# A change to a kernel

A Trainium2 kernel in Tile for eight cores. Each change is traced through the code before it is run; then its result is given, and at the end why.

## The inputs

From the reference program:

~~~python
D_MODEL = 1024
BATCH = 1
SEQ = 256
DEPTH = 2
HEAD_DIM = 64
BLOCK_Q = 128
A_HEADS = 8
A_KV_HEADS = 2
A_WINDOW = 128
B_HEADS = 8
B_KV_HEADS = 2
CMP_LEN = 32
CMP_STRIDE = 16
CMP_HIDDEN = 256
SLC_BLOCK = 64
SLC_TOPN = 8
B_WINDOW = 256
N_ATT_HEADS = A_HEADS + B_HEADS
A_Q_W = A_HEADS * HEAD_DIM
A_KV_W = A_KV_HEADS * HEAD_DIM
B_Q_W = B_HEADS * HEAD_DIM
B_KV_W = B_KV_HEADS * HEAD_DIM
N_GATES = 3 * B_HEADS
IN_SPLITS = (A_Q_W, A_KV_W, A_KV_W, B_Q_W, B_KV_W, B_KV_W, B_KV_W, B_KV_W, B_KV_W, B_KV_W, N_GATES)
IN_PROJ_W = sum(IN_SPLITS)
ATT_W = N_ATT_HEADS * HEAD_DIM
GMLP_W = D_MODEL
GMLP_GROUPS = 8
GMLP_CHUNK = 128
D_FF = 2816
N_EXPERTS = 8
TOP_K = 2
D_FF_EXPERT = 3584
MOE_BLOCK = 256
DN_ALPHA = (2.0 * DEPTH) ** 0.25
DN_BETA = (8.0 * DEPTH) ** -0.25
LN_EPS = 1e-5
N_EVEN = (DEPTH + 1) // 2
N_ODD = DEPTH // 2
kernel_name = 'hybrid_swa_nsa_gmlp_moe_deepnorm'
~~~

The reference program's inputs, by name, type and shape, before any split over the cores:

~~~text
x: bfloat16 [1, 256, 1024]
att_w_in: bfloat16 [1, 1024, 2072]
att_sinks: bfloat16 [1, 8]
cmp_pe_k: bfloat16 [1, 32, 64]
cmp_wk1: bfloat16 [1, 2048, 256]
cmp_wk2: bfloat16 [1, 256, 64]
cmp_pe_v: bfloat16 [1, 32, 64]
cmp_wv1: bfloat16 [1, 2048, 256]
cmp_wv2: bfloat16 [1, 256, 64]
att_w_o: bfloat16 [1, 1024, 1024]
ffn_w_gate: bfloat16 [1, 1024, 2816]
ffn_w_up: bfloat16 [1, 1024, 2816]
ffn_w_down: bfloat16 [1, 2816, 1024]
gmlp_w_in: bfloat16 [1, 1024, 2048]
gmlp_ln_g: bfloat16 [1, 1024]
gmlp_ln_b: bfloat16 [1, 1024]
gmlp_w_s: bfloat16 [1, 8, 128, 128]
gmlp_b_s: bfloat16 [1, 8, 128]
gmlp_w_out: bfloat16 [1, 1024, 1024]
moe_w_router: bfloat16 [1, 1024, 8]
moe_w_gate: bfloat16 [1, 8, 1024, 3584]
moe_w_up: bfloat16 [1, 8, 1024, 3584]
moe_w_down: bfloat16 [1, 8, 3584, 1024]
ln_g: bfloat16 [2, 2, 1024]
ln_b: bfloat16 [2, 2, 1024]
~~~

## The kernel

This version passes the check below.

~~~python
import numpy as np
from concourse import mybir
import concourse.bass as bass
F32 = mybir.dt.float32
BF16 = mybir.dt.bfloat16
U32 = mybir.dt.uint32
ACT = mybir.ActivationFunctionType
ALU = mybir.AluOpType
AX = mybir.AxisListType
SYNC = mybir.DependencyInfo(mybir.DependencyClass.Sync, mybir.DependencyReason.DATA)
NOSYNC = mybir.DependencyInfo(mybir.DependencyClass.NoSync, mybir.DependencyReason.DATA)
GROUPS = [list(range(8))]
CORES = ("core_a", "core_b", "hbm")
ALPHA = float((2.0 * 2) ** 0.25)
EPS = 1e-5
BIG = 1e30
CAP = 96
def input_shard_spec():
    quarter = ("core_b", "hbm")
    return {
        "cmp_wk1": (None, None, quarter),
        "cmp_wv1": (None, None, quarter),
        "cmp_wk2": (None, quarter, None),
        "cmp_wv2": (None, quarter, None),
        "att_sinks": (None, CORES),
        "ffn_w_gate": (None, None, CORES),
        "ffn_w_up": (None, None, CORES),
        "ffn_w_down": (None, CORES, None),
        "gmlp_ln_g": (None, CORES),
        "gmlp_ln_b": (None, CORES),
        "gmlp_w_s": (None, CORES, None, None),
        "gmlp_b_s": (None, CORES, None),
        "gmlp_w_out": (None, CORES, None),
        "moe_w_gate": (None, CORES, None, None),
        "moe_w_up": (None, CORES, None, None),
        "moe_w_down": (None, CORES, None, None),
    }
def _tables():
    bf = mybir.dt.np(BF16) if hasattr(mybir.dt, "np") else None
    import ml_dtypes
    bf = ml_dtypes.bfloat16
    q = np.arange(128)[:, None]
    k = np.arange(128)[None, :]
    diag = np.where(k <= q, q - k, BIG)
    off_a = np.where(k > q, 128 + q - k, BIG)
    off_b = 128 + q - k
    w = np.arange(16)[None, :]
    cmps = []
    for j in range(2):
        d = (j * 128 + q) - (16 * w + 31)
        cmps.append(np.where((d >= 0) & (w < 15), d, BIG))
    dist = np.concatenate([off_a, diag, off_b, diag] + cmps, axis=1).astype(np.float32)
    ident = np.eye(128, dtype=np.float32)
    upper = (np.arange(128)[:, None] < np.arange(128)[None, :]).astype(np.float32)
    ones = np.ones((128, 128), np.float32)
    avg = np.full((128, 128), 1.0 / 1024, np.float32)
    iota = np.broadcast_to(np.arange(256, dtype=np.float32)[None, :], (128, 256))
    tril_t = (np.arange(128)[:, None] <= np.arange(128)[None, :]).astype(np.float32)
    cb = np.concatenate([ident, upper, ones, avg, iota, tril_t, dist], axis=1).astype(bf)
    n = np.arange(1, 17, dtype=np.float32)
    slopes = (2.0 ** (-8.0 * n / 16)).astype(np.float32)
    per_core = np.zeros((8, 128, 8), np.float32)
    t = np.arange(128)
    for c in range(8):
        per_core[c, :, 0] = -slopes[c]
        per_core[c, :, 1] = -slopes[8 + c]
        per_core[c, :, 2] = c
        per_core[c, :, 3] = (t >= 31)
        per_core[c, :, 4] = 1.0
        per_core[c, :, 5] = EPS
    return cb, per_core
def kernel(tc, ins, outs):
    nc = tc.nc
    out = outs[0]
    TE, VE, SE, GP, SP = nc.tensor, nc.vector, nc.scalar, nc.gpsimd, nc.sync
    cb_np, pc_np = _tables()
    cb_d = nc.inline_tensor(cb_np, name="cb_table")
    pc_d = nc.inline_tensor(pc_np, name="pc_table")
    NCB = cb_np.shape[1]
    pid = nc.partition_id()
    grp = pid // 4
    import contextlib
    stack = contextlib.ExitStack()
    perm = stack.enter_context(tc.tile_pool(name="perm", bufs=1))
    psum = stack.enter_context(tc.tile_pool(name="psum", bufs=1, space=bass.MemoryType.PSUM))
    xch = stack.enter_context(tc.tile_pool(name="xch", bufs=1))
    def T(pool, shape, dt, name, **kw):
        return pool.tile(shape, dt, name=name, tag=kw.pop("tag", name), **kw)
    def bank(name, shape=(128, 512), dt=F32, tag="b1", bufs=7):
        return psum.tile(list(shape), dt, name=name, tag=tag, bufs=bufs)
    cb = T(perm, [128, NCB], BF16, "cb")
    ident = cb[:, 0:128]
    upper = cb[:, 128:256]
    ones = cb[:, 256:384]
    avg = cb[:, 384:512]
    iota = cb[:, 512:768]
    trilT = cb[:, 768:896]
    dist0 = 896
    pc = T(perm, [128, 8], F32, "pc")
    nslA, nslB, pidf = pc[:, 0:1], pc[:, 1:2], pc[:, 2:3]
    epst = pc[:, 5:6]
    wg = T(perm, [128, 8, 3584], BF16, "wg")
    wu0 = T(perm, [128, 8, 2048], BF16, "wu0")
    early = tc.tile_pool(name="early", bufs=1)
    E = early.__enter__()
    fpool = tc.tile_pool(name="fpool", bufs=1, side="right")
    Fp = fpool.__enter__()
    x_sb = T(E, [128, 2, 1024], BF16, "x_sb")
    xin = ins["x"][0].rearrange("(j p) d -> p j d", j=2)
    SE.dma_start(out=cb[:, 0:256], in_=cb_d[:, 0:256])
    for j in range(2):
        SP.dma_start(out=x_sb[:, j], in_=xin[:, j])
    SE.dma_start(out=pc[:], in_=pc_d[bass.ds(pid, 1), :, :].rearrange("o p f -> p (o f)"))
    warm = T(perm, [128, 512], BF16, "warm")
    GP.memset(warm[:], 0.0)
    dmy = T(perm, [128, 2], F32, "dmy")
    SE.activation(dmy[:, 0:1], warm[:, 0:1], ACT.Exp)
    wps = psum.tile([128, 512], F32, name="wps", tag="wps", bufs=1)
    def warmup(n, after=None):
        for i in range(n):
            m = TE.matmul(wps[:], lhsT=warm[:, 0:128], rhs=warm[:], start=True, stop=True)
            if i == 0 and after is not None:
                tc.add_manual_dep(m.ins, after.ins.name, SYNC, reason="spread")
    warmup(10)
    vec = T(E, [66, 128], BF16, "vec")
    pev = T(E, [32, 128], BF16, "pev")
    GP.dma_start(out=pev[0:16], in_=ins["cmp_pe_k"][0].rearrange("(m two) h -> m (two h)", two=2))
    GP.dma_start(out=pev[16:32], in_=ins["cmp_pe_v"][0].rearrange("(m two) h -> m (two h)", two=2))
    sink = T(E, [128, 1], BF16, "sink")
    GP.dma_start(out=sink[:], in_=ins["att_sinks"][0:1, 0:1].to_broadcast([128, 1]))
    cw2 = T(E, [128, 64], BF16, "cw2")
    GP.dma_start(out=cw2[0:64], in_=ins["cmp_wk2"][0])
    GP.dma_start(out=cw2[64:128], in_=ins["cmp_wv2"][0])
    GP.dma_start(out=vec[0:32], in_=ins["ln_g"].rearrange("l i (c f) -> (l i c) f", f=128))
    GP.dma_start(out=vec[32:64], in_=ins["ln_b"].rearrange("l i (c f) -> (l i c) f", f=128))
    GP.dma_start(out=vec[64:65], in_=ins["gmlp_ln_g"][:, :])
    GP.dma_start(out=vec[65:66], in_=ins["gmlp_ln_b"][:, :])
    SE.dma_start(out=cb[:, 256:], in_=cb_d[:, 256:])
    w_in = T(E, [128, 8, 643], BF16, "w_in")
    wsrc = ins["att_w_in"][0].rearrange("(k p) n -> p k n", p=128)
    def wload(dst, src_off, width, dyn):
        SP.dma_start(out=w_in[:, :, dst : dst + width], in_=wsrc[:, :, bass.ds(dyn + src_off, width)])
    cw1 = T(E, [128, 2, 16, 64], BF16, "cw1")
    wload(0, 1408, 64, grp * 64)
    wload(64, 1280, 64, grp * 64)
    wload(128, 0, 64, pid * 64)
    wload(192, 768, 64, pid * 64)
    wload(256, 512, 64, grp * 64)
    wload(320, 1536, 64, grp * 64)
    wload(384, 1792, 64, grp * 64)
    SP.dma_start(out=cw1[:, 0], in_=ins["cmp_wk1"][0].rearrange("(m p) h -> p m h", p=128))
    SP.dma_start(out=cw1[:, 1], in_=ins["cmp_wv1"][0].rearrange("(m p) h -> p m h", p=128))
    wload(448, 640, 64, grp * 64)
    wload(512, 1664, 64, grp * 64)
    wload(576, 1920, 64, grp * 64)
    wload(640, 2048, 3, pid * 3)
    pf_prev = []
    pf_todo = []
    def pf(n, after=None):
        for i in range(min(n, len(pf_todo))):
            dst, src = pf_todo.pop(0)
            d = SP.dma_start(out=dst, in_=src)
            if pf_prev:
                tc.add_manual_dep(d.ins, pf_prev[-1].ins.name, NOSYNC, reason="load order")
            if i == 0 and after is not None:
                tc.add_manual_dep(d.ins, after.ins.name, SYNC, reason="keep the queue clear for the exchange")
            if len(pf_prev) >= 2:
                tc.add_manual_dep(d.ins, pf_prev[-2].ins.name, SYNC, reason="load window")
            pf_prev.append(d)
    mg = ins["moe_w_gate"][0, 0].rearrange("(k p) n -> p k n", p=128)
    mu = ins["moe_w_up"][0, 0].rearrange("(k p) n -> p k n", p=128)
    for f in range(14):
        sl = slice(f * 256, (f + 1) * 256)
        pf_todo.append((wg[:, :, sl], mg[:, :, sl]))
        if f < 8:
            pf_todo.append((wu0[:, :, sl], mu[:, :, sl]))
    wo = T(E, [128, 1024], BF16, "wo")
    fg = T(Fp, [128, 8, 352], BF16, "fg")
    fu = T(Fp, [128, 8, 352], BF16, "fu")
    fd = T(Fp, [128, 3, 1024], BF16, "fd")
    gw = T(Fp, [128, 8, 256], BF16, "gw")
    gwo = T(Fp, [128, 1024], BF16, "gwo")
    gsrc = ins["gmlp_w_in"][0].rearrange("(k p) n -> p k n", p=128)
    pf_todo[0:0] = [
        (wo[0:64], ins["att_w_o"][0, bass.ds(pid * 64, 64)]),
        (wo[64:128], ins["att_w_o"][0, bass.ds(pid * 64 + 512, 64)]),
        (fg[:], ins["ffn_w_gate"][0].rearrange("(k p) n -> p k n", p=128)),
        (fu[:], ins["ffn_w_up"][0].rearrange("(k p) n -> p k n", p=128)),
        (fd[:, 0:2], ins["ffn_w_down"][0, 0:256].rearrange("(k p) n -> p k n", p=128)),
        (fd[0:96, 2], ins["ffn_w_down"][0, 256:352]),
        (gw[:, :, 0:128], gsrc[:, :, bass.ds(pid * 128, 128)]),
        (gw[:, :, 128:256], gsrc[:, :, bass.ds(pid * 128 + 1024, 128)]),
        (gwo[:], ins["gmlp_w_out"][0]),
    ]
    pf(2)
    w_s = T(Fp, [128, 128], BF16, "w_s")
    SP.dma_start(out=w_s[:], in_=ins["gmlp_w_s"][0, 0])
    bs_row = T(Fp, [1, 128], BF16, "bs_row")
    SP.dma_start(out=bs_row[:], in_=ins["gmlp_b_s"][0])
    lb_row = T(Fp, [1, 128], BF16, "lb_row")
    SP.dma_start(out=lb_row[:], in_=ins["gmlp_ln_b"][:, :])
    wr = T(perm, [128, 8, 8], BF16, "wr")
    SP.dma_start(out=wr[:], in_=ins["moe_w_router"][0].rearrange("(k p) n -> p k n", p=128))
    order = tc.manual_schedule(engines={mybir.EngineType.PE, mybir.EngineType.DVE, mybir.EngineType.Activation})
    order.__enter__()
    def mm(o, l, r, start=True, stop=True, **kw):
        return TE.matmul(o, lhsT=l, rhs=r, start=start, stop=stop, **kw)
    xT = T(E, [128, 8, 2, 128], BF16, "xT")
    for j in range(2):
        tp = bank(f"xtp{j}", (128, 8, 128), BF16)
        for c in range(8):
            TE.transpose(tp[:, c], x_sb[:, j, c * 128 : (c + 1) * 128], ident)
        VE.tensor_copy(xT[:, 0:4, j], tp[:, 0:4])
        SE.copy(xT[:, 4:8, j], tp[:, 4:8])
    xTf = xT[:].rearrange("p c j t -> p c (j t)")
    pps = bank("pps", (128, 32), BF16)
    TE.transpose(pps[:], pev[:], ident[0:32, 0:32])
    peT = T(E, [128, 32], F32, "peT")
    VE.tensor_copy(peT[:], pps[:])
    peK, peV = peT[:, 0:16], peT[:, 16:32]
    biasA = T(E, [128, 256], F32, "biasA")
    biasB = T(E, [128, 288], F32, "biasB")
    VE.tensor_scalar(biasA[:], cb[:, dist0 : dist0 + 256], nslA, None, ALU.mult)
    VE.tensor_scalar(biasB[:], cb[:, dist0 + 256 : dist0 + 544], nslB, None, ALU.mult)
    pcv = [bank(f"pcv{h}", (128, 256)) for h in range(2)]
    for k in range(8):
        mm(pcv[0][:], w_in[:, k, 0:128], xTf[:, k], start=k == 0, stop=k == 7)
    for k in range(8):
        mm(pcv[1][0:64], w_in[:, k, 64:128], xTf[:, k], start=k == 0, stop=k == 7)
    for k in range(8):
        mm(pcv[1][64:128], w_in[:, k, 0:64], xTf[:, k], start=k == 0, stop=k == 7)
    pq = bank("pq", (128, 256))
    pk = bank("pk", (128, 256))
    for k in range(8):
        mm(pq[:], w_in[:, k, 128:256], xTf[:, k], start=k == 0, stop=k == 7)
    for k in range(8):
        mm(pk[:], w_in[:, k, 256:384], xTf[:, k], start=k == 0, stop=k == 7)
    qT = T(E, [128, 256], BF16, "qT")
    kT = T(E, [128, 256], BF16, "kT")
    SE.mul(qT[:], pq[:], 0.125)
    SE.copy(kT[:], pk[:])
    winK = T(E, [128, 16, 15], BF16, "winK")
    winV = T(E, [128, 16, 15], BF16, "winV")
    def windows(dst, pe, lo, hi):
        for h in range(2):
            rows = slice(0, 64) if h == 0 else slice(64, 128)
            src = lo if h == 0 else hi
            for half in range(2):
                v = src[:, 16 * half : 16 * half + 240].rearrange("p (w m two) -> p m w two", w=15, two=2)[:, :, :, h]
                VE.tensor_tensor(
                    dst[rows, half * 8 : half * 8 + 8],
                    v,
                    pe[rows, half * 8 : half * 8 + 8].unsqueeze(2).to_broadcast([64, 8, 15]),
                    ALU.add,
                )
    windows(winK, peK, pcv[1][0:64], pcv[0][64:128])
    windows(winV, peV, pcv[0][0:64], pcv[1][64:128])
    sinkf = T(E, [128, 2], F32, "sinkf")
    VE.tensor_scalar(sinkf[:, 0:1], sink[:], -1.0, None, ALU.mult)
    VE.tensor_copy(sinkf[:, 1:2], sink[:])
    negm = T(E, [128, 8], F32, "negm")
    den = T(E, [128, 8], F32, "den")
    sA = T(E, [128, 2, 256], F32, "sA")
    sW = T(E, [128, 2, 256], F32, "sW")
    sS = T(E, [128, 2, 256], F32, "sS")
    sC = T(E, [128, 2, 15], F32, "sC")
    eA = T(E, [128, 2, 256], BF16, "eA")
    eW = T(E, [128, 2, 256], BF16, "eW")
    eS = T(E, [128, 2, 256], BF16, "eS")
    eC = T(E, [128, 2, 15], BF16, "eC")
    rr = T(E, [128, 8], F32, "rr")
    dg = T(E, [128, 8, 128], BF16, "dg")
    esk = T(E, [128, 2], F32, "esk")
    def scores(name, q_rows, kt):
        ps = bank(name, (128, 2, 256))
        rows = slice(q_rows, q_rows + 64)
        mm(ps[:, 0, 128:256], qT[rows, 0:128], kt[rows, 0:128])
        mm(ps[:, 1], qT[rows, 128:256], kt[rows, 0:256])
        return ps
    def soft_max(ps, s, bias, col, init):
        for j in range(2):
            sl = slice(128, 256) if j == 0 else slice(0, 256)
            VE.tensor_tensor_reduce(
                s[:, j, sl], ps[:, j, sl], bias[:, sl], -1.0, init, ALU.add, ALU.min, negm[:, col + j : col + j + 1]
            )
    def soft_exp(s, e, col):
        for j in range(2):
            sl = slice(128, 256) if j == 0 else slice(0, 256)
            SE.activation(
                e[:, j, sl], s[:, j, sl], ACT.Exp, scale=-1.0, bias=negm[:, col + j : col + j + 1],
                accum_out=den[:, col + j : col + j + 1],
            )
    def diags(col, gate=None):
        VE.reciprocal(rr[:, col : col + 2], den[:, col : col + 2])
        if gate is not None:
            VE.tensor_tensor(rr[:, col : col + 2], rr[:, col : col + 2], gate, ALU.mult)
        for i in (col, col + 1):
            VE.tensor_scalar(dg[:, i], ident, rr[:, i : i + 1], None, ALU.mult)
    def ptrans(name, e, col):
        ps = bank(name, (128, 3, 128))
        mm(ps[:, 0], e[:, 0, 128:256], dg[:, col])
        mm(ps[:, 1], e[:, 1, 0:128], dg[:, col + 1])
        mm(ps[:, 2], e[:, 1, 128:256], dg[:, col + 1])
        return ps, T(E, [128, 3, 128], BF16, name + "_sb")
    psA = scores("psA", 0, kT)
    psS = scores("psS", 64, kT)
    hk = bank("hk", (128, 15))
    for b, win in enumerate((winK, winV)):
        for m in range(16):
            mm(hk[64 * b : 64 * b + 64], cw1[:, b, m], win[:, m], start=m == 0, stop=m == 15)
    pkw = bank("pkw", (128, 256))
    for k in range(8):
        mm(pkw[64:128], w_in[:, k, 384:448], xTf[:, k], start=k == 0, stop=k == 7)
    soft_max(psA, sA, biasA, 0, sinkf[:, 0:1])
    hkb = T(E, [128, 15], BF16, "hkb")
    hx = T(E, [128, 3, 15], F32, "hx")
    kwT = T(E, [128, 256], BF16, "kwT")
    soft_exp(sA, eA, 0)
    SE.activation(hx[:, 0], hk[:], ACT.Square)
    VE.tensor_scalar(hx[:, 0], hx[:, 0], 0.044715, 1.0, ALU.mult, ALU.add)
    VE.tensor_tensor(hx[:, 1], hx[:, 0], hk[:], ALU.mult)
    SE.activation(hx[:, 2], hx[:, 1], ACT.Tanh, scale=0.7978845608028654)
    SE.copy(kwT[64:128], pkw[64:128])
    soft_max(psS, sS, biasB, 4, 3e38)
    VE.tensor_scalar(hx[:, 2], hx[:, 2], 0.5, 0.5, ALU.mult, ALU.add)
    VE.tensor_tensor(hkb[:], hx[:, 2], hk[:], ALU.mult)
    soft_exp(sS, eS, 4)
    pc2 = [bank(f"pc2{b}", (128, 15)) for b in range(2)]
    for b in range(2):
        mm(pc2[b][64:128], cw2[64 * b : 64 * b + 64], hkb[64 * b : 64 * b + 64])
    psW = scores("psW", 64, kwT)
    csend = T(E, [128, 2, 15], F32, "csend")
    GP.memset(csend[0:64], 0.0)
    for b in range(2):
        csop = VE.tensor_copy(csend[64:128, b], pc2[b][64:128])
    crecv = T(E, [128, 8, 30], F32, "crecv")
    with tc.collective(replica_groups=GROUPS, shared_outs=[crecv[:]], sems=1) as cc:
        inc = cc.remote_dma_broadcast_einops(
            crecv[:], csend[:].rearrange("p a w -> p (a w)"), remote_sem=cc.sems[0], repeat="R p f -> S p R f"
        )
        cc.wait_inc(cc.sems[0], inc, acquire=[crecv[:]])
    pf(6, csop)
    SE.activation(esk[:], negm[:, 0:2], ACT.Exp, bias=sinkf[:, 1:2], scale=1.0)
    pv = bank("pv", (128, 2, 195))
    for j in range(2):
        for k in range(8):
            mm(pv[:, j], xT[:, k, j], w_in[:, k, 448:643], start=k == 0, stop=k == 7)
    soft_max(psW, sW, biasB, 2, 3e38)
    VE.tensor_tensor(den[:, 0:2], den[:, 0:2], esk[:], ALU.add)
    diags(0)
    ptA, ptA_sb = ptrans("ptA", eA, 0)
    soft_exp(sW, eW, 2)
    vv = T(E, [128, 2, 192], BF16, "vv")
    gt = T(E, [128, 2, 3], F32, "gt")
    SE.activation(gt[:], pv[:, :, 192:195], ACT.Tanh, scale=0.5)
    SE.copy(vv[:], pv[:, :, 0:192])
    VE.tensor_scalar(gt[:], gt[:], 0.5, 0.5, ALU.mult, ALU.add)
    VE.tensor_tensor(gt[:, :, 0], gt[:, :, 0], pc[:, 3:5], ALU.mult)
    diags(4, gt[:, :, 1])
    ptS, ptS_sb = ptrans("ptS", eS, 4)
    SE.copy(ptA_sb[:], ptA[:])
    diags(2, gt[:, :, 2])
    ptW, ptW_sb = ptrans("ptW", eW, 2)
    mine = crecv[64:128, bass.ds(grp * 4, 4), :].rearrange("p r f -> p f r")
    csum = T(E, [128, 30], F32, "csum")
    VE.tensor_reduce(csum[64:128], mine, AX.X, ALU.add)
    kcT = T(E, [128, 30], BF16, "kcT")
    VE.tensor_copy(kcT[64:128], csum[64:128])
    SE.copy(ptS_sb[:], ptS[:])
    psC = bank("psC", (128, 2, 15))
    for j in range(2):
        mm(psC[:, j], qT[64:128, j * 128 : (j + 1) * 128], kcT[64:128, 0:15])
    pvt = bank("pvt", (128, 128), BF16)
    TE.transpose(pvt[0:15, 0:64], kcT[64:128, 15:30], ident[64:128, 64:128])
    pot = bank("pot", (128, 2, 128))
    pot2 = bank("pot2", (128, 2, 128))
    mm(pot[0:64, 0], vv[:, 0, 0:64], ptA_sb[:, 0])
    mm(pot[0:64, 1], vv[:, 0, 0:64], ptA_sb[:, 1], stop=False)
    mm(pot[0:64, 1], vv[:, 1, 0:64], ptA_sb[:, 2], start=False)
    for j in range(2):
        VE.tensor_tensor_reduce(
            sC[:, j], psC[:, j], biasB[:, 256 + 16 * j : 271 + 16 * j], -1.0, 3e38, ALU.add, ALU.min, negm[:, 6 + j : 7 + j]
        )
    for j in range(2):
        SE.activation(
            eC[:, j], sC[:, j], ACT.Exp, scale=-1.0, bias=negm[:, 6 + j : 7 + j], accum_out=den[:, 6 + j : 7 + j]
        )
    VE.tensor_copy(ptW_sb[:], ptW[:])
    vcm = T(E, [15, 64], BF16, "vcm")
    VE.tensor_copy(vcm[:], pvt[0:15, 0:64])
    diags(6, gt[:, :, 0])
    oT = T(E, [128, 2, 128], BF16, "oT")
    SE.copy(oT[0:64], pot[0:64])
    psc = bank("ptC", (128, 2, 128))
    for j in range(2):
        mm(psc[0:15, j], eC[:, j], dg[:, 6 + j])
    ptC = T(E, [15, 2, 128], BF16, "ptC_sb")
    for j in range(2):
        seq = []
        for off, pt in ((64, ptS_sb), (128, ptW_sb)):
            if j == 0:
                seq.append((vv[:, 0, off : off + 64], pt[:, 0]))
            else:
                seq.append((vv[:, 0, off : off + 64], pt[:, 1]))
                seq.append((vv[:, 1, off : off + 64], pt[:, 2]))
        (VE.tensor_copy, SE.copy)[j](ptC[:, j], psc[0:15, j])
        seq.append((vcm[:], ptC[:, j]))
        for n, (l, r) in enumerate(seq):
            mm(pot2[64:128, j], l, r, start=n == 0, stop=n == len(seq) - 1)
    VE.tensor_copy(oT[64:128, 0], pot2[64:128, 0])
    SE.copy(oT[64:128, 1], pot2[64:128, 1])
    warmup(2)
    xres = T(E, [128, 8, 32], F32, "xres")
    VE.tensor_copy(xres[:], xTf[:, :, bass.ds(pid * 32, 32)])
    xres = xres[:].rearrange("p c t -> p (c t)")
    vps = bank("vps", (128, 66), BF16)
    TE.transpose(vps[:], vec[:], ident[0:66, 0:66])
    vecT = T(perm, [128, 66], F32, "vecT")
    def ln_gb(l, i):
        o = (l * 2 + i) * 8
        return vecT[:, o : o + 8], vecT[:, 32 + o : 32 + o + 8]
    glnG = vecT[:, 64:65]
    d3_last = [None]
    def preload(func, after):
        SE.activation(dmy[:, 0:1], after, func, scale=0.0)
    def load_ln(after):
        SE.preload_act_table_set("natural_log_exp_and_others")
    def exchange_rows(emit, name, npf, rh, nwarm=6):
        snd = T(xch, [128, 8, 8, 32], BF16, name + "_s", tag="snd", bufs=1)
        ops = []
        for c in range(8):
            ps = bank(f"{name}{c}", (128, 256))
            emit(c, ps[:])
            cp = SE.copy if c % 2 == 0 else VE.tensor_copy
            op = cp(snd[:, :, c, :], ps[:].rearrange("p (s t) -> p s t", t=32))
            for o in ops[(c + 1) % 2 :: 2]:
                tc.declare_no_dep(op.ins, o.ins.name, reason="chunks of the send tile do not overlap")
            ops.append(op)
        last = ops[-1]
        d = T(xch, [128, 8, 256], BF16, name + "_d", tag="rcv", bufs=2)
        with tc.collective(replica_groups=GROUPS, shared_outs=[d[:]], sems=1) as cc:
            inc = cc.remote_dma_broadcast_einops(
                d[:], snd[:].rearrange("p s c t -> p (s c t)"), remote_sem=cc.sems[0], rearrange="R p (S f) -> S p R f"
            )
            cc.wait_inc(cc.sems[0], inc, acquire=[d[:]])
        ps = res_sum(rh, name)
        warmup(nwarm)
        load_ln(snd[:, 7, 6, 0:1])
        pf(npf, last)
        d3_last[:] = [last]
        return d, ps
    def gather_cols(src, name, npf=0, after=None):
        g = T(xch, [128, 8, 256], BF16, name, tag="rcv", bufs=2)
        with tc.collective(replica_groups=GROUPS, shared_outs=[g[:]], sems=1) as cc:
            inc = cc.remote_dma_broadcast_einops(g[:], src, remote_sem=cc.sems[0], repeat="R p f -> S p R f")
            cc.wait_inc(cc.sems[0], inc, acquire=[g[:]])
        pf(npf, after)
        return g
    def rsqrt_(out, var):
        SE.activation(out, var, ACT.Ln)
        return SE.activation(out, out, ACT.Exp, scale=-0.5)
    def residual(xf, name):
        rh = T(perm, [128, 2, 256], BF16, name + "_rh", tag="ln_rh")
        VE.tensor_scalar(rh[:, 0], xf, ALPHA, None, ALU.mult)
        VE.scalar_tensor_tensor(rh[:, 1], xf, ALPHA, rh[:, 0], ALU.mult, ALU.subtract)
        return rh
    def res_sum(rh, name):
        ps = [bank(f"{name}_sum{h}", (128, 128)) for h in range(2)]
        for h in range(2):
            mm(ps[h][:], ident, rh[:, 0, h * 128 : h * 128 + 128], stop=False)
            mm(ps[h][:], ident, rh[:, 1, h * 128 : h * 128 + 128], start=False, stop=False)
        return ps
    def add_norm(d, ps, l, i, name, pre=None, last=False):
        sq = [T(perm, [128, 128], BF16, f"{name}_sq{h}", tag=f"ln_sq{h}") for h in range(2)]
        zb = [T(perm, [128, 128], BF16, f"{name}_zb{h}", tag=f"ln_zb{h}") for h in range(2)]
        for h in range(2):
            for r in range(8):
                mm(ps[h][:], ident, d[:, r, h * 128 : h * 128 + 128], start=False, stop=r == 7)
        SE.activation(sq[0][:], ps[0][:], ACT.Square)
        VE.tensor_copy(zb[1][:], ps[1][:])
        VE.tensor_copy(zb[0][:], ps[0][:])
        SE.activation(sq[1][:], ps[1][:], ACT.Square)
        st = bank(name + "_st", (128, 64))
        for c in range(8):
            mm(st[:, 0:32], avg, zb[c // 4][:, c % 4 * 32 : c % 4 * 32 + 32], start=c == 0, stop=c == 7)
        for c in range(8):
            mm(st[:, 32:64], avg, sq[c // 4][:, c % 4 * 32 : c % 4 * 32 + 32], start=c == 0, stop=c == 7)
        mean = T(perm, [128, 32], F32, name + "_mean", tag="ln_mean")
        VE.tensor_copy(mean[:], st[:, 0:32])
        m2 = T(perm, [128, 32], F32, name + "_m2", tag="ln_m2")
        VE.tensor_tensor(m2[:], mean[:], mean[:], ALU.mult)
        g, b = ln_gb(l, i)
        var = T(perm, [128, 32], F32, name + "_var", tag="ln_var")
        VE.tensor_tensor(var[:], st[:, 32:64], m2[:], ALU.subtract)
        VE.tensor_scalar(var[:], var[:], 0.0, EPS, ALU.max, ALU.add)
        std = T(perm, [128, 32], F32, name + "_std", tag="ln_std")
        rsqrt_(std[:], var[:])
        zc = T(perm, [128, 8, 32], F32, name + "_zc", tag="ln_zc")
        for h in range(2):
            VE.tensor_tensor(
                zc[:, 4 * h : 4 * h + 4],
                ps[h][:].rearrange("p (c t) -> p c t", t=32),
                mean[:].unsqueeze(1).to_broadcast([128, 4, 32]),
                ALU.subtract,
            )
        if pre is not None:
            preload(pre, std[:, 0:1])
        zg = T(perm, [128, 8, 32], F32, name + "_zg", tag="ln_zg")
        GP.tensor_tensor(zg[:], zc[:], g.unsqueeze(2).to_broadcast([128, 8, 32]), ALU.mult)
        rstd = std
        warmup(4)
        zn = T(perm, [128, 8, 32], F32, name + "_zn", tag="ln_zc")
        VE.tensor_tensor(zn[:], zg[:], rstd[:].unsqueeze(1).to_broadcast([128, 8, 32]), ALU.mult)
        xb = T(perm, [128, 32, 8], BF16, name + "_xb", tag="ln_xb")
        xop = VE.tensor_tensor(xb[:].rearrange("p t c -> p c t"), zn[:], b.unsqueeze(2).to_broadcast([128, 8, 32]), ALU.add)
        if not last:
            warmup(4, xop)
        xf = None
        if not last:
            xf = T(perm, [128, 8, 32], F32, name + "_xf", tag="ln_xf", bufs=2)
            GP.tensor_tensor(xf[:], zn[:], b.unsqueeze(2).to_broadcast([128, 8, 32]), ALU.add)
        return xb, xf, xop
    oTf = oT[:].rearrange("p j t -> p (j t)")
    rh0 = residual(xres, "res0")
    d1, s1 = exchange_rows(lambda c, o: mm(o, wo[:, c * 128 : (c + 1) * 128], oTf), "mix1", 4, rh0, 2)
    wst = bank("wst", (128, 128), BF16)
    TE.transpose(wst[:], w_s[:], ident)
    wsT = T(Fp, [128, 128], BF16, "wsT")
    VE.tensor_tensor(wsT[:], wst[:], trilT, ALU.mult)
    prs = bank("prs", (128, 128))
    mm(prs[0:1], ones[:, 0:1], wsT[:])
    rs_row = T(Fp, [1, 128], BF16, "rs_row")
    rs_lo = T(Fp, [1, 128], BF16, "rs_lo")
    rs_f = T(Fp, [1, 128], F32, "rs_f")
    VE.tensor_copy(rs_f[:], prs[0:1])
    VE.tensor_copy(rs_row[:], rs_f[:])
    VE.tensor_tensor(rs_lo[:], rs_f[:], rs_row[:], ALU.subtract)
    pB = bank("pB", (128, 128))
    mm(pB[:], lb_row[:], rs_row[:], stop=False)
    mm(pB[:], lb_row[:], rs_lo[:], start=False, stop=False)
    mm(pB[:], ones[0:1, :], bs_row[:], start=False)
    gB = T(Fp, [128, 128], F32, "gB")
    VE.tensor_copy(gB[:], pB[:])
    VE.tensor_copy(vecT[:], vps[:])
    x1b, x1f, xo1 = add_norm(d1, s1, 0, 0, "ln1", pre=ACT.Silu)
    xg1 = gather_cols(x1b[:].rearrange("p t c -> p (t c)"), "xg1", 0)
    rh1 = residual(x1f[:].rearrange("p c t -> p (c t)"), "res1")
    early.__exit__(None, None, None)
    dpool = tc.tile_pool(name="dpool", bufs=1, reuse_waits="tile")
    D = dpool.__enter__()
    wd = T(D, [128, 28, 1024], BF16, "wd")
    md = ins["moe_w_down"][0, 0].rearrange("(f p) n -> p f n", p=128)
    for h in range(2):
        for f in range(0, 28, 4):
            sl = (slice(None), slice(f, f + 4), slice(512 * h, 512 * h + 512))
            pf_todo.append((wd[sl], md[sl]))
    pf(9, xo1)
    def cols(g, k, j=None):
        v = g[:].rearrange("p r (t c) -> p (r t) c", c=8)
        return v[:, :, k] if j is None else v[:, j * 128 : (j + 1) * 128, k]
    hT = T(Fp, [128, 3, 256], BF16, "hT")
    for f in range(3):
        n = 128 if f < 2 else 96
        ps = bank(f"ffn{f}", (128, 2, 256))
        for a, w in enumerate((fg, fu)):
            for k in range(8):
                mm(ps[0:n, a], w[:, k, f * 128 : f * 128 + n], cols(xg1, k), start=k == 0, stop=k == 7)
        sg = T(Fp, [128, 256], BF16, f"sg{f}", tag="sg", bufs=2)
        SE.activation(sg[0:n], ps[0:n, 0], ACT.Silu)
        VE.tensor_tensor(hT[0:n, f], ps[0:n, 1], sg[0:n], ALU.mult)
    def emit_ffd(c, o):
        for f in range(3):
            n = 128 if f < 2 else 96
            mm(o, fd[0:n, f, c * 128 : (c + 1) * 128], hT[0:n, f], start=f == 0, stop=f == 2)
    d2, s2 = exchange_rows(emit_ffd, "ffn", 3, rh1)
    x2b, x2f, xo2 = add_norm(d2, s2, 0, 1, "ln2", pre=ACT.Gelu_apprx_tanh)
    xg2 = gather_cols(x2b[:].rearrange("p t c -> p (t c)"), "xg2", 2, xo2)
    rh2 = residual(x2f[:].rearrange("p c t -> p (c t)"), "res2")
    pgv = bank("pgv", (128, 2, 128))
    for j in range(2):
        for k in range(8):
            mm(pgv[:, j], cols(xg2, k, j), gw[:, k, 128:256], start=k == 0, stop=k == 7)
    pgu = bank("pgu", (128, 256))
    for k in range(8):
        mm(pgu[:], gw[:, k, 0:128], cols(xg2, k), start=k == 0, stop=k == 7)
    gv = T(Fp, [128, 2, 128], F32, "gv")
    vst = T(Fp, [128, 4], F32, "vst")
    gsq = T(Fp, [128, 2, 128], F32, "gsq")
    for j in range(2):
        SE.activation(gv[:, j], pgv[:, j], ACT.Gelu_apprx_tanh, accum_out=vst[:, j : j + 1])
        gop = VE.tensor_tensor_reduce(gsq[:, j], gv[:, j], gv[:, j], 1.0 / 1024, 0.0, ALU.mult, ALU.add, vst[:, 2 + j : 3 + j])
    gu = T(Fp, [128, 2, 128], F32, "gu")
    guop = SE.activation(gu[:].rearrange("p j t -> p (j t)"), pgu[:], ACT.Gelu_apprx_tanh)
    load_ln(gu[:, 1, 0:1])
    vall = T(Fp, [128, 8, 4], F32, "vall")
    with tc.collective(replica_groups=GROUPS, shared_outs=[vall[:]], sems=1) as cc:
        inc = cc.remote_dma_broadcast_einops(vall[:], vst[:], remote_sem=cc.sems[0], repeat="R p f -> S p R f")
        cc.wait_inc(cc.sems[0], inc, acquire=[vall[:]])
    pf(4, guop)
    vs4 = T(Fp, [128, 4], F32, "vs4")
    VE.tensor_reduce(vs4[:], vall[:].rearrange("p r f -> p f r"), AX.X, ALU.add)
    gvar = T(Fp, [128, 2], F32, "gvar")
    gmean = T(Fp, [128, 2], F32, "gmean")
    VE.scalar_tensor_tensor(gvar[:], vs4[:, 0:2], 1.0 / 1024**2, vs4[:, 0:2], ALU.mult, ALU.mult)
    VE.tensor_scalar(gmean[:], vs4[:, 0:2], 1.0 / 1024, None, ALU.mult)
    VE.tensor_tensor(gvar[:], vs4[:, 2:4], gvar[:], ALU.subtract)
    gvop = VE.tensor_scalar(gvar[:], gvar[:], 0.0, EPS, ALU.max, ALU.add)
    warmup(4)
    warmup(3, gvop)
    grs = T(Fp, [128, 2], F32, "grs")
    rsqrt_(grs[:], gvar[:])
    vh = T(Fp, [128, 2, 128], BF16, "vh")
    pm = bank("pm", (128, 2, 128))
    for j in range(2):
        VE.tensor_scalar(vh[:, j], gv[:, j], gmean[:, j : j + 1], grs[:, j : j + 1], ALU.subtract, ALU.mult)
        mm(pm[:, j], vh[:, j], wsT[:])
    zT = T(Fp, [128, 2, 128], BF16, "zT")
    mx = T(Fp, [128, 2, 128], F32, "mx")
    for j in range(2):
        VE.scalar_tensor_tensor(mx[:, j], pm[:, j], glnG, gB[:], ALU.mult, ALU.add)
        VE.tensor_tensor(zT[:, j], mx[:, j], gu[:, j], ALU.mult)
    zTf = zT[:].rearrange("p j t -> p (j t)")
    d3, s3 = exchange_rows(lambda c, o: mm(o, gwo[:, c * 128 : (c + 1) * 128], zTf), "mix2", 0, rh2)
    fpool.__exit__(None, None, None)
    mpool = tc.tile_pool(name="mpool", bufs=1, side="right", reuse_waits="tile")
    M = mpool.__enter__()
    wu1 = T(M, [128, 8, 1536], BF16, "wu1")
    for f in range(8, 14):
        pf_todo.insert(f - 8, (wu1[:, :, (f - 8) * 256 : (f - 7) * 256], mu[:, :, f * 256 : (f + 1) * 256]))
    pf(3, d3_last[0])
    def wu_(k, f):
        return wu0[:, k, f * 128 : (f + 1) * 128] if f < 16 else wu1[:, k, (f - 16) * 128 : (f - 15) * 128]
    x3b, x3f, xo3 = add_norm(d3, s3, 1, 0, "ln3", pre=ACT.Silu)
    xg3 = gather_cols(x3b[:].rearrange("p t c -> p (t c)"), "xg3")
    rh3 = residual(x3f[:].rearrange("p c t -> p (c t)"), "res3")
    pf(100, xo3)
    plg = bank("plg", (128, 2, 8))
    for j in range(2):
        for c in range(8):
            mm(plg[:, j], cols(xg3, c, j), wr[:, c], start=c == 0, stop=c == 7)
    lg = T(M, [128, 2, 8], F32, "lg")
    VE.tensor_copy(lg[:], plg[:])
    x3t = T(xch, [128, 2, 1024], BF16, "x3t", tag="snd", bufs=1)
    top = T(M, [128, 2, 8], F32, "top")
    tix = T(M, [128, 2, 8], U32, "tix")
    for j in range(2):
        VE.max(top[:, j], lg[:, j])
    for j in range(2):
        VE.max_index(tix[:, j], top[:, j], lg[:, j])
    for j in range(2):
        tp = bank(f"x3tp{j}", (128, 1024), BF16)
        for c in range(8):
            TE.transpose(tp[:, c * 128 : (c + 1) * 128], cols(xg3, c, j), ident)
        x3ps = tp
        if j == 0:
            SE.copy(x3t[:, 0], tp[:])
    hot = T(M, [128, 2, 2], F32, "hot")
    VE.tensor_scalar(hot[:], tix[:, :, 0:2], pidf, None, ALU.is_equal)
    selb = T(M, [128, 2], BF16, "selb")
    VE.tensor_tensor(selb[:], hot[:, :, 0], hot[:, :, 1], ALU.add)
    ppos = bank("ppos", (128, 4))
    mm(ppos[:, 0:1], upper, selb[:, 0:1])
    mm(ppos[:, 1:2], upper, selb[:, 1:2], stop=False)
    mm(ppos[:, 1:2], ones, selb[:, 0:1], start=False)
    sel = T(M, [128, 2], F32, "sel")
    VE.tensor_tensor(sel[:], hot[:, :, 0], hot[:, :, 1], ALU.add)
    VE.tensor_copy(x3t[:, 1], x3ps[:])
    gg = T(M, [128, 2, 2], F32, "gg")
    pos = T(M, [128, 2], F32, "pos")
    VE.tensor_copy(pos[:], ppos[:, 0:2])
    P = T(M, [128, 2, CAP], BF16, "P")
    PG = T(M, [128, 2, CAP], BF16, "PG")
    for j in range(2):
        VE.tensor_scalar(P[:, j], iota[:, 0:CAP], pos[:, j : j + 1], sel[:, j : j + 1], ALU.is_equal, ALU.mult)
    xgT = T(M, [128, 8, CAP], BF16, "xgT")
    for h in range(2):
        pgt = bank(f"pgt{h}", (128, 4, 128))
        for c in range(4):
            for j in range(2):
                cc_ = h * 4 + c
                mm(pgt[:, c, 0:CAP], x3t[:, j, cc_ * 128 : (cc_ + 1) * 128], P[:, j], start=j == 0, stop=j == 1)
        (VE.tensor_copy if h == 0 else SE.copy)(xgT[:, h * 4 : h * 4 + 4], pgt[:, :, 0:CAP])
    dlt = T(M, [128, 2], F32, "dlt")
    VE.tensor_tensor(dlt[:], top[:, :, 1], top[:, :, 0], ALU.subtract)
    SE.activation(dlt[:], dlt[:], ACT.Tanh, scale=0.5)
    VE.tensor_scalar(gg[:, :, 0], dlt[:], -0.5, 0.5, ALU.mult, ALU.add)
    VE.tensor_scalar(gg[:, :, 1], dlt[:], 0.5, 0.5, ALU.mult, ALU.add)
    VE.tensor_tensor(gg[:], gg[:], hot[:], ALU.mult)
    gate = T(M, [128, 2], F32, "gate")
    VE.tensor_tensor(gate[:], gg[:, :, 0], gg[:, :, 1], ALU.add)
    for j in range(2):
        VE.tensor_scalar(PG[:, j], iota[:, 0:CAP], pos[:, j : j + 1], gate[:, j : j + 1], ALU.is_equal, ALU.mult)
    hE = T(M, [128, 28, CAP], BF16, "hE")
    for q in range(7):
        pg_ = bank(f"mg{q}", (128, 4, 128))
        pu_ = bank(f"mu{q}", (128, 4, 128))
        for f4 in range(4):
            f = q * 4 + f4
            for k in range(8):
                mm(pg_[:, f4, 0:CAP], wg[:, k, f * 128 : (f + 1) * 128], xgT[:, k], start=k == 0, stop=k == 7)
            for k in range(8):
                mm(pu_[:, f4, 0:CAP], wu_(k, f), xgT[:, k], start=k == 0, stop=k == 7)
        sgE = T(M, [128, 4, CAP], BF16, f"sgE{q}", tag="sgE", bufs=2)
        SE.activation(sgE[:], pg_[:, :, 0:CAP], ACT.Silu)
        VE.tensor_tensor(hE[:, q * 4 : q * 4 + 4], pu_[:, :, 0:CAP], sgE[:], ALU.mult)
    pst = bank("pst", (128, 2, 128), BF16)
    for j in range(2):
        TE.transpose(pst[0:CAP, j], PG[:, j], ident)
    Sg = T(M, [CAP, 2, 128], BF16, "Sg")
    VE.tensor_copy(Sg[:], pst[0:CAP])
    Sgf = Sg[:].rearrange("p j t -> p (j t)")
    yT = T(M, [128, 8, CAP], BF16, "yT")
    yR = T(M, [CAP, 1024], BF16, "yR")
    def down(c):
        py = bank(f"py{c}", (128, 128))
        for f in range(28):
            mm(py[:, 0:CAP], wd[:, f, c * 128 : (c + 1) * 128], hE[:, f], start=f == 0, stop=f == 27)
        (VE.tensor_copy if c % 2 else SE.copy)(yT[:, c], py[:, 0:CAP])
    def flip(lo, hi):
        pyt = bank(f"pyt{lo}", (128, 512), BF16)
        for c in range(lo, hi):
            TE.transpose(pyt[0:CAP, (c - lo) * 128 : (c - lo + 1) * 128], yT[:, c], ident)
        n = (hi - lo) * 64
        VE.tensor_copy(yR[:, lo * 128 : lo * 128 + n], pyt[0:CAP, 0:n])
        SE.copy(yR[:, lo * 128 + n : hi * 128], pyt[0:CAP, n : 2 * n])
    def emit_moe(c, o):
        if c == 0:
            for k in range(4):
                down(k)
            flip(0, 2)
            down(4)
            down(5)
            flip(2, 4)
            down(6)
            flip(4, 6)
        if c == 4:
            down(7)
            flip(6, 8)
        mm(o, yR[:, c * 128 : (c + 1) * 128], Sgf)
    d4, s4 = exchange_rows(emit_moe, "moe", 0, rh3)
    x4b, _, _ = add_norm(d4, s4, 1, 1, "ln4", last=True)
    pot4 = bank("pot4", (128, 256), BF16)
    for c in range(8):
        q, h = c // 2, c % 2
        TE.transpose(pot4[q * 32 : (q + 1) * 32, h * 128 : (h + 1) * 128], x4b[:, :, c], ident)
    orow = T(M, [128, 256], BF16, "orow")
    VE.tensor_copy(orow[:], pot4[:])
    oall = gather_cols(orow[:], "oall")
    orr = out[0].rearrange("(r t) (q f) -> q t r f", t=32, q=4)
    for q in range(4):
        (SP, SE)[q % 2].dma_start(out=orr[q], in_=oall[q * 32 : (q + 1) * 32])
    order.__exit__(None, None, None)
    mpool.__exit__(None, None, None)
    dpool.__exit__(None, None, None)
    stack.close()
~~~

## The check

Each version is built for the chip and then run in the instruction-level simulator with its race detector on. The run must end, and the outputs must be finite and agree with the reference within bounds. A version can fail by a data race, a semaphore race, a deadlock, NaN or inf, wrong values, a read of memory that it has not written, or a refusal by the build. The simulator fills memory that was never written with NaN and refuses most reads of bytes that still belong to an earlier tile. Tile gives a tile its slot at its first write; tiles of one tag take their slots in the order in which the code first writes them, while other ready work may be reordered; a deadlock over slots is found when the kernel is built.

## Change 1, to the kernel above

~~~diff
--- before.py
+++ after.py
@@ -4,6 +4,7 @@
 F32 = mybir.dt.float32
 BF16 = mybir.dt.bfloat16
 U32 = mybir.dt.uint32
+I32 = mybir.dt.int32
 ACT = mybir.ActivationFunctionType
 ALU = mybir.AluOpType
 AX = mybir.AxisListType
@@ -14,7 +15,7 @@
 ALPHA = float((2.0 * 2) ** 0.25)
 EPS = 1e-5
 BIG = 1e30
-CAP = 96
+SLOTS = 256
 def input_shard_spec():
     quarter = ("core_b", "hbm")
     return {
@@ -662,24 +663,51 @@
     mm(ppos[:, 0:1], upper, selb[:, 0:1])
     mm(ppos[:, 1:2], upper, selb[:, 1:2], stop=False)
     mm(ppos[:, 1:2], ones, selb[:, 0:1], start=False)
+    mm(ppos[:, 2:3], ones, selb[:, 0:1], stop=False)
+    mm(ppos[:, 2:3], ones, selb[:, 1:2], start=False)
+    cnt = T(M, [1, 2], I32, "cnt")
+    VE.tensor_scalar(cnt[:, 0:1], ppos[0:1, 2:3], 1.0, None, ALU.max)
+    VE.tensor_scalar(cnt[:, 1:2], ppos[0:1, 2:3], 128.5, 255.0, ALU.is_gt, ALU.mult)
+    n_pe = TE.value_load(cnt[:, 0:1], min_val=1, max_val=SLOTS)
+    n_act = SE.value_load(cnt[:, 0:1], min_val=1, max_val=SLOTS)
+    n_dve = VE.value_load(cnt[:, 0:1], min_val=1, max_val=SLOTS)
+    w_pe = TE.value_load(cnt[:, 1:2], min_val=0, max_val=255)
+    shp, shw = TE.shape_register(0), TE.shape_register(1)
+    TE.move_shape([shp, shw], [[(1, n_pe)], [(1, w_pe + 1)]])
+    sha, shv = SE.shape_register(0), VE.shape_register(0)
+    SE.move_shape([sha], [[(1, n_act), (256, 2)]])
+    VE.move_shape([shv], [[(1, n_dve), (256, 2)]])
+    sha1, shv1 = SE.shape_register(1), VE.shape_register(1)
+    SE.move_shape([sha1], [[(1, n_act)]])
+    VE.move_shape([shv1], [[(1, n_dve)]])
+    def mmn(o, l, r, start=True, stop=True):
+        return TE.matmul(o.shape_from_register(shp), lhsT=l, rhs=r.shape_from_register(shp), start=start, stop=stop)
+    def copyn(eng, o, i):
+        if eng is SE:
+            return SE.activation(o.shape_from_register(sha), i.shape_from_register(sha), ACT.Copy)
+        return VE.tensor_copy(o.shape_from_register(shv), i.shape_from_register(shv))
+    def copyn1(eng, o, i):
+        if eng is SE:
+            return SE.activation(o.shape_from_register(sha1), i.shape_from_register(sha1), ACT.Copy)
+        return VE.tensor_copy(o.shape_from_register(shv1), i.shape_from_register(shv1))
     sel = T(M, [128, 2], F32, "sel")
     VE.tensor_tensor(sel[:], hot[:, :, 0], hot[:, :, 1], ALU.add)
     VE.tensor_copy(x3t[:, 1], x3ps[:])
     gg = T(M, [128, 2, 2], F32, "gg")
     pos = T(M, [128, 2], F32, "pos")
     VE.tensor_copy(pos[:], ppos[:, 0:2])
-    P = T(M, [128, 2, CAP], BF16, "P")
-    PG = T(M, [128, 2, CAP], BF16, "PG")
-    for j in range(2):
-        VE.tensor_scalar(P[:, j], iota[:, 0:CAP], pos[:, j : j + 1], sel[:, j : j + 1], ALU.is_equal, ALU.mult)
-    xgT = T(M, [128, 8, CAP], BF16, "xgT")
-    for h in range(2):
-        pgt = bank(f"pgt{h}", (128, 4, 128))
-        for c in range(4):
+    P = T(M, [128, 2, SLOTS], BF16, "P")
+    PG = T(M, [128, 2, SLOTS], BF16, "PG")
+    for j in range(2):
+        VE.tensor_scalar(P[:, j], iota, pos[:, j : j + 1], sel[:, j : j + 1], ALU.is_equal, ALU.mult)
+    xgT = T(M, [128, 8, SLOTS], BF16, "xgT")
+    for h in range(4):
+        pgt = bank(f"pgt{h}", (128, 2, 256))
+        for c in range(2):
             for j in range(2):
-                cc_ = h * 4 + c
-                mm(pgt[:, c, 0:CAP], x3t[:, j, cc_ * 128 : (cc_ + 1) * 128], P[:, j], start=j == 0, stop=j == 1)
-        (VE.tensor_copy if h == 0 else SE.copy)(xgT[:, h * 4 : h * 4 + 4], pgt[:, :, 0:CAP])
+                cc_ = h * 2 + c
+                mmn(pgt[:, c], x3t[:, j, cc_ * 128 : (cc_ + 1) * 128], P[:, j], start=j == 0, stop=j == 1)
+        copyn(VE if h % 2 == 0 else SE, xgT[:, h * 2 : h * 2 + 2], pgt[:])
     dlt = T(M, [128, 2], F32, "dlt")
     VE.tensor_tensor(dlt[:], top[:, :, 1], top[:, :, 0], ALU.subtract)
     SE.activation(dlt[:], dlt[:], ACT.Tanh, scale=0.5)
@@ -689,40 +717,43 @@
     gate = T(M, [128, 2], F32, "gate")
     VE.tensor_tensor(gate[:], gg[:, :, 0], gg[:, :, 1], ALU.add)
     for j in range(2):
-        VE.tensor_scalar(PG[:, j], iota[:, 0:CAP], pos[:, j : j + 1], gate[:, j : j + 1], ALU.is_equal, ALU.mult)
-    hE = T(M, [128, 28, CAP], BF16, "hE")
-    for q in range(7):
-        pg_ = bank(f"mg{q}", (128, 4, 128))
-        pu_ = bank(f"mu{q}", (128, 4, 128))
-        for f4 in range(4):
-            f = q * 4 + f4
+        VE.tensor_scalar(PG[:, j], iota, pos[:, j : j + 1], gate[:, j : j + 1], ALU.is_equal, ALU.mult)
+    def hE(f):
+        return wg[:, f % 2, f // 2 * 256 : f // 2 * 256 + 256]
+    for q in range(14):
+        pg_ = bank(f"mg{q}", (128, 2, 256))
+        pu_ = bank(f"mu{q}", (128, 2, 256))
+        for f2 in range(2):
+            f = q * 2 + f2
             for k in range(8):
-                mm(pg_[:, f4, 0:CAP], wg[:, k, f * 128 : (f + 1) * 128], xgT[:, k], start=k == 0, stop=k == 7)
+                mmn(pg_[:, f2], wg[:, k, f * 128 : (f + 1) * 128], xgT[:, k], start=k == 0, stop=k == 7)
             for k in range(8):
-                mm(pu_[:, f4, 0:CAP], wu_(k, f), xgT[:, k], start=k == 0, stop=k == 7)
-        sgE = T(M, [128, 4, CAP], BF16, f"sgE{q}", tag="sgE", bufs=2)
-        SE.activation(sgE[:], pg_[:, :, 0:CAP], ACT.Silu)
-        VE.tensor_tensor(hE[:, q * 4 : q * 4 + 4], pu_[:, :, 0:CAP], sgE[:], ALU.mult)
-    pst = bank("pst", (128, 2, 128), BF16)
-    for j in range(2):
-        TE.transpose(pst[0:CAP, j], PG[:, j], ident)
-    Sg = T(M, [CAP, 2, 128], BF16, "Sg")
-    VE.tensor_copy(Sg[:], pst[0:CAP])
-    Sgf = Sg[:].rearrange("p j t -> p (j t)")
-    yT = T(M, [128, 8, CAP], BF16, "yT")
-    yR = T(M, [CAP, 1024], BF16, "yR")
+                mmn(pu_[:, f2], wu_(k, f), xgT[:, k], start=k == 0, stop=k == 7)
+        sgE = T(M, [128, 2, SLOTS], BF16, f"sgE{q}", tag="sgE", bufs=2)
+        SE.activation(sgE[:], pg_[:], ACT.Silu)
+        VE.tensor_tensor(wg[:, 0:2, q * 256 : (q + 1) * 256], pu_[:], sgE[:], ALU.mult)
+    yT = wg[:, 2, 0:2048].rearrange("p (c n) -> p c n", n=256)
+    yR = [wg[:, 3 + h, 0:1024] for h in range(2)]
+    GP.memset(yT, 0.0)
+    GP.memset(yR[1], 0.0)
+    Sg = [T(M, [128, 256], BF16, f"Sg{h}") for h in range(2)]
+    for h in range(2):
+        pst = bank(f"pst{h}", (128, 2, 128), BF16)
+        for j in range(2):
+            TE.transpose(pst[:, j], PG[:, j, h * 128 : (h + 1) * 128], ident)
+        VE.tensor_copy(Sg[h][:], pst[:].rearrange("p j t -> p (j t)"))
     def down(c):
-        py = bank(f"py{c}", (128, 128))
+        py = bank(f"py{c}", (128, 256))
         for f in range(28):
-            mm(py[:, 0:CAP], wd[:, f, c * 128 : (c + 1) * 128], hE[:, f], start=f == 0, stop=f == 27)
-        (VE.tensor_copy if c % 2 else SE.copy)(yT[:, c], py[:, 0:CAP])
+            mmn(py[:], wd[:, f, c * 128 : (c + 1) * 128], hE(f), start=f == 0, stop=f == 27)
+        copyn1(VE if c % 2 else SE, yT[:, c], py[:])
     def flip(lo, hi):
-        pyt = bank(f"pyt{lo}", (128, 512), BF16)
-        for c in range(lo, hi):
-            TE.transpose(pyt[0:CAP, (c - lo) * 128 : (c - lo + 1) * 128], yT[:, c], ident)
-        n = (hi - lo) * 64
-        VE.tensor_copy(yR[:, lo * 128 : lo * 128 + n], pyt[0:CAP, 0:n])
-        SE.copy(yR[:, lo * 128 + n : hi * 128], pyt[0:CAP, n : 2 * n])
+        for h in range(2):
+            pyt = bank(f"pyt{lo}_{h}", (128, 256), BF16)
+            for c in range(lo, hi):
+                TE.transpose(pyt[:, (c - lo) * 128 : (c - lo + 1) * 128], yT[:, c, h * 128 : (h + 1) * 128], ident)
+            n = (hi - lo) * 128
+            (VE.tensor_copy, SE.copy)[h](yR[h][:, lo * 128 : hi * 128], pyt[:, 0:n])
     def emit_moe(c, o):
         if c == 0:
             for k in range(4):
@@ -733,10 +764,16 @@
             flip(2, 4)
             down(6)
             flip(4, 6)
-        if c == 4:
+        if c == 5:
             down(7)
-            flip(6, 8)
-        mm(o, yR[:, c * 128 : (c + 1) * 128], Sgf)
+            flip(6, 7)
+        if c == 7:
+            flip(7, 8)
+        mm(o, yR[0][:, c * 128 : (c + 1) * 128], Sg[0][:], stop=False)
+        TE.matmul(
+            o.shape_from_register(shw), lhsT=yR[1][:, c * 128 : (c + 1) * 128],
+            rhs=Sg[1][:].shape_from_register(shw), start=False, stop=True,
+        )
     d4, s4 = exchange_rows(emit_moe, "moe", 0, rh3)
     x4b, _, _ = add_norm(d4, s4, 1, 1, "ln4", last=True)
     pot4 = bank("pot4", (128, 256), BF16)
~~~

### Trace

1. The diff, in order.
 - Constants: adds `I32`; `CAP = 96` becomes `SLOTS = 256`.
 - Count: `ppos[:, 2:3]` is filled by two more matmuls. `cnt` [1, 2] int32 is written by VectorE. Five `value_load`s and six shape registers hold n on TensorE, ScalarE and VectorE, and w + 1 on TensorE. Helpers `mmn`, `copyn` and `copyn1` are added.
 - Gather: `P`, `PG` and `xgT` widen to 256 columns; four `pgt` banks of [128, 2, 256].
 - Experts: `hE` moves into `wg` rows 0 and 1; 14 trips with `pg_`/`pu_` of [128, 2, 256]; `sgE` is [128, 2, 256].
 - Down: `yT` sits in `wg` row 2 and `yR` in rows 3 and 4, with memsets; `Sg` is two tiles; `py` is 256 wide; `flip` works in halves.
 - `emit_moe`: the second-half matmul runs under `shw`; `down(7)` and the last flips move.

2. Is the count right? `selb` is 1 where a token chose this core. `ones` as stationary operand sums over 128 partitions, and the pair `stop=False` / `start=False` adds both halves, so every partition of `ppos[:, 2:3]` holds the count. The start on column 2 clears the bank's bits but no data (the Trainium skill on PSUM says that only bits are cleared), and columns 0 and 1 are finished by then. `ppos` has 4 columns, so index 2 is inside. `cnt[:, 0:1]` = max(count, 1); `cnt[:, 1:2]` = 255 or 0. Both are written before any `value_load`, on tracked tiles. For a count of 70: n = 70, w + 1 = 1. The range 1 to 256 covers every count.

3. Do the shapes fit? `sha`/`shv` are `[(1, n), (256, 2)]`: n elements, then two blocks 256 elements apart. `xgT[:, 2h:2h+2]` and `pgt[:]` both have blocks 256 elements apart, in their own dtypes. `shp` is `[(1, n)]`, used on `pgt[:, c]` and `P[:, j]`, both unit step. A [2, 256] fp32 tile is 2048 bytes, exactly one bank. This closes.

4. Who writes `P` and `PG`? `iota` is `cb[:, 512:768]`, 256 columns, exact in bf16 up to 255, so all 256 columns are written. Positions of chosen tokens run from 0 to count - 1; unchosen rows are zeroed by `sel` or `gate`. `xgT` gets only columns 0 to n - 1, and its only reader is `mmn(..., xgT[:, k])`, whose rhs has the same n. No unwritten byte of `xgT` is read.

5. Does `hE` overwrite weights still needed? Trip q = 0 reads `wg[:, k, 0:256]` for all k, then VectorE writes `wg[:, 0:2, 0:256]`. Trip 1 reads columns 256 to 511, so those are untouched. Trip 13 uses 3328 to 3583. `hE(f)` for f = 2q + f2 is row f2, columns 256q to 256q + 255, the block that `pu_[:, f2]` produced. The write comes after its own trip's matmuls in code, so Tile gives it the write-after-read wait. `yT` covers row 2 and columns 0 to 2047, `yR` rows 3 and 4: their memsets follow all 14 trips in code and conflict with those reads through the same tile `wg`, so they wait. `GP.memset` is on SBUF, legal for GpSimd.

6. What do the readers of `pg_` and `pu_` cover? The writers are `mmn(pg_[:, f2], ...)` and `mmn(pu_[:, f2], ...)`, each on columns 0 to n - 1. The readers are `SE.activation(sgE[:], pg_[:], ACT.Silu)` and `VE.tensor_tensor(wg[:, 0:2, ...], pu_[:], sgE[:], ALU.mult)`, with no shape register: 2 × 256 columns. Question: does anything write columns n to 255 of these two tiles?

7. First trip, n = 70. `mg0` is a new tile of tag `b1`, 7 slots. The matmuls write columns 0 to 69 of block 0 and of block 1, which is 560 of 2048 bytes per partition. No memset touches the tile. The matmul with `start=True` clears the bank's bits, not its data. Columns 70 to 255 and 326 to 511 therefore hold what the slot's previous tile left: tiles such as `x3tp0`, 1024 bf16, filled a whole bank. The same is true of `mu0`. Trip 7 and trip 13 look alike, though there the slot's previous tiles are `mg` or `mu` tiles, which themselves wrote only n columns per block, so the leftovers are older still.

8. Could the leftovers be harmless? Numerically, nearly so. Garbage in `hE(f)` columns at and past n is never consumed, since `mmn(py[:], ..., hE(f))` reads n columns; stale fp32 values, or bf16 pairs seen as fp32, would likely be finite. But the check refuses most reads of bytes that still belong to an earlier tile, and the bytes at columns 70 and up of `pg_` were never written under that name. Only n = 256 would make the read fully covered. CAP = 96 passing the check above means that the count is most likely at most 96 on every core, so the gap exists on every core.

9. Do the remaining readers have the same gap? `copyn(..., pgt[:])` and `copyn1(..., py[:])` read n columns only: closed. `yT` beyond n is zeroed by the memset and is read in full by `flip`: closed. `pyt` is written over all 128 partitions and read over the columns written: `flip(6, 7)` and `flip(7, 8)` use n = 128. `yR[1]` is filled by the flips.

10. `emit_moe`: c = 5 reads columns 640 to 767 from `flip(4, 6)`; c = 6 reads 768 to 895 from `flip(6, 7)` made at c = 5; c = 7 reads 896 to 1023 from `flip(7, 8)`. The first matmul writes all 256 columns of `o`, and the second adds to column 0 alone when w + 1 = 1, where `yR[1]` is zero because slots past 127 are empty. `stop` on a partial shape does nothing to the data (the Trainium skill says that `last_mm` has no observable effect). Values are right.

11. Space: the removed `hE` (5376 bytes), `yT` and `yR` outweigh the growth of `P`, `PG`, `xgT`, `sgE` and `Sg`. No growth, so this closes.

12. Weighing: the count, the shapes, the `wg` reuse and the output order hold. The full-width reads of `pg_[:]` and `pu_[:]` after n-column writes are met on every schedule at trip 0, before any result of the experts leaves the core. The forecast is a refusal for reading another tile's bytes. The doubt is whether a register-shaped write is credited with its full static extent, in which case the stale columns would stay unused and the version would pass.

Verdict before the run: it reads memory that it has not written, or goes out of bounds (chance of passing: 29 in 100).

### Result

The version read memory that it had not written, or went out of bounds.

~~~text
concourse.bass_interp.WorkerFailure: Worker process crashed during simulation: 1 (exit code 1), 2 (exit code 1), 3 (exit code 1), 4 (exit code 1), 5 (exit code 1), 6 (exit code 1), 7 (exit code 1), 8 (exit code 1)
Worker 1 raised RuntimeError: Attempt to read data for psum tensor mg0_1237 (id: 76) accessed memory that's potentially conflicting with
- x3tp0_1099 (line 91, id: 69)
(The other workers' errors are in this exception's `raised`, and on stderr.)
~~~

## Trying a fix

Steps 6 to 8 found it: mg0 is the first `pg_`, written only on n columns per block, and `SE.activation(sgE[:], pg_[:], ACT.Silu)` reads all 512 floats, meeting bytes of x3tp0. `pu_[:]` has the same gap. Every trip needs both tiles covered.

~~~diff
--- before.py
+++ after.py
@@ -724,4 +724,6 @@
         pg_ = bank(f"mg{q}", (128, 2, 256))
         pu_ = bank(f"mu{q}", (128, 2, 256))
+        VE.memset(pg_[:], 0.0)
+        VE.memset(pu_[:], 0.0)
         for f2 in range(2):
             f = q * 2 + f2
~~~

Each memset covers all 2048 bytes of its tile before the matmuls; `start=True` still overwrites the first n columns, and the others become Silu(0) * 0 = 0. No tile is added, and VectorE clears a trip's banks after the previous trip's product, so no circular wait appears. `pgt` and `py` are read through registers. The doubt is a hidden fault in the untried down projection or the `shw` matmul. Chance of passing: 77 in 100.

The patched version passed the check.

The run confirms that zeroing `pg_` and `pu_` closes the refused reads, and that nothing hidden behind them fails the check; the version was not run on a chip. No run tested either memset alone. The patch cures the read and keeps the register-shaped matmuls. It adds an order: in the manual VectorE order both memsets follow the previous trip's product, and each trip's matmuls wait for them. Silu and the product stay full width.

## Why change 1 failed

The rule that decides the case is that the simulator refuses most reads of bytes which still belong to an earlier tile, the activation's read of `pg_[:]` among them; it comes from the stated check. Before the change, the matmuls wrote and the readers read the same static columns, `0:CAP`, so the unwritten rest of each bank was never read.

On a chip the stale columns would reach only columns of `hE(f)` from n up. `mmn(py[:], ..., hE(f))` reads n columns, and the excess of `yT` is zeroed separately, so by the code the result would not change; only the checker objects (not run).

The trace in hindsight. The forecast of a refusal was right, and steps 6 to 8 decided it; step 7 even named the former owner.

Step 1 is false in one count: it says "Five `value_load`s", and the diff adds four (two on TensorE, one each on ScalarE and VectorE); nothing later rests on it.

Step 11 says: "the removed `hE` (5376 bytes), `yT` and `yR` outweigh the growth". Removed: 5376 + 1536 + 2048 = 8960 bytes per partition. Growth: `P` and `PG` 640 each, `xgT` 2560, `sgE` 2 × (1024 − 768) = 512, `Sg` 1024 − 512 = 512, together 4864. The claim holds; it leaves out `cnt`, 8 bytes, and the sum still falls.

Step 12's doubt, whether a register-shaped write is credited with its full static extent, is settled: it is not. Step 8's inference that the gap exists on every core fits all eight workers crashing, though only worker 1's message is printed; its guess of at most 96 tokens is not tested by the first run or by that of the patched version.

To carry over. When a producer's width becomes a runtime register shape, check that each reader of its tile, in PSUM or in SBUF, reads no more than the producer wrote, or that the remaining elements it reads were written under that tile's name.
